# A change to a kernel

A Trainium2 kernel in raw Bass. Each change is traced through the code before it is run; then its result is given, and at the end why.

## The inputs

From the reference program:

~~~python
D_MODEL = 1024
BATCH = 1
SEQ = 128
DEPTH = 2
DEC_BATCH = 1
DEC_SEQ = 256
PAST_LEN = 128
GRID_W = 64
N_LAYERS_AB = (DEPTH + 1) // 2
N_LAYERS_C = DEPTH // 2
EPS = 1e-6
LRU_WIDTH = D_MODEL
LRU_BLOCKS = 8
LRU_C = 8.0
CONV_W = 4
CONV_PAD = (2, 1)
GDN_HEADS = 8
GDN_DK = 128
GDN_DV = 128
GDN_QKV = 2 * GDN_HEADS * GDN_DK + GDN_HEADS * GDN_DV
GDN_CHUNK = 64
GLA_HEADS = 4
GLA_DK = D_MODEL // 2 // GLA_HEADS
GLA_DV = D_MODEL // GLA_HEADS
GLA_RANK = 16
GLA_TAU = 16.0
GLA_CHUNK = 32
N_EXPERTS = 16
N_GROUPS = 4
TOP_K = 2
D_EXPERT = 512
AB_IN = 2 * LRU_WIDTH + GDN_QKV + GDN_HEADS * GDN_DV + 4 * GDN_HEADS
AB_MIX = LRU_WIDTH + GDN_HEADS * GDN_DV
C_IN = 2 * GLA_HEADS * GLA_DK + 2 * GLA_HEADS * GLA_DV + 2 * GLA_RANK
C_MIX = GLA_HEADS * GLA_DV
kernel_name = "hybrid_rglru_gdn_gla_moe_prefix_diffusion_step"
F32 = jnp.float32
~~~

The reference program's inputs, by name, type and shape:

~~~text
x_prompt: float32 [1, 128, 1024]
x_sample: float32 [1, 256, 1024]
state_lru: float32 [1, 1, 2, 1024]
state_gdn: float32 [1, 1, 2, 8, 128, 128]
state_gla: float32 [1, 1, 2, 4, 128, 256]
c: float32 [1, 1024]
c_ctx: float32 [1024]
ada_w: float32 [2, 1024, 6144]
ada_b: float32 [2, 6144]
norm1_g: float32 [2, 1024]
norm2_g: float32 [2, 1024]
final_norm_g: float32 [1024]
ab_w_in: float32 [1, 1024, 6176]
lru_conv_w: float32 [1, 4, 1024]
lru_conv_b: float32 [1, 1024]
lru_wa: float32 [1, 2, 8, 128, 128]
lru_ba: float32 [1, 2, 1024]
lru_wx: float32 [1, 2, 8, 128, 128]
lru_bx: float32 [1, 2, 1024]
lru_lam: float32 [1, 2, 1024]
gdn_conv_w: float32 [1, 4, 3072]
gdn_conv_b: float32 [1, 3072]
gdn_a_log: float32 [1, 2, 8]
gdn_dt_bias: float32 [1, 2, 8]
gdn_norm_g: float32 [1, 128]
ab_w_out: float32 [1, 2048, 1024]
gla_w_in: float32 [1, 1024, 3104]
gla_w2: float32 [1, 2, 16, 512]
gla_b2: float32 [1, 2, 512]
gla_norm_g: float32 [1, 256]
gla_w_out: float32 [1, 1024, 1024]
router_w: float32 [1024, 16]
router_b: float32 [16]
moe_w_gate: float32 [2, 16, 1024, 512]
moe_w_up: float32 [2, 16, 1024, 512]
moe_w_down: float32 [2, 16, 512, 1024]
~~~

## The kernel

This version passes the check below. Parts that the changes do not touch are left out, as marked.

~~~python
import concourse.bass as bass
from concourse import mybir
from contextlib import ExitStack
import numpy as np
P = 128
D = 1024
KD = D // P
T_PROMPT, T_SAMPLE = 128, 256
T = T_PROMPT + T_SAMPLE
NT = T // P
SEGS = ((0, 0, T_PROMPT), (1, T_PROMPT, T_SAMPLE))
GRID_W = 64
# ... lines 13 to 16 left out
DK = 128
E, DE = 16, 512
GLA_H, GLA_V = 4, 256
SUB = 32
SLOT = 2048
RING = 6
LEVELS = 7
CLAMP = 60.0
LRU_GATES = (4, 9, 14, 19)
LRU_FACTORS = tuple(b + 1 for b in LRU_GATES)
LRU_SCANS = tuple(b + 2 for b in LRU_GATES)
# ... lines 28 to 41 stand in the diff
        out[name] = (at, at + n)
        at += n
    return out, at
VC, NV = columns(_V)
CC, NCONST = columns(_C)
def constants():
    c = np.zeros((P, NCONST), np.float32)
    def put(name, a):
        c[:a.shape[0], CC[name][0]:CC[name][0] + a.shape[1]] = a
# ... lines 51 to 57 left out
    for d in range(2):
        for n in range(1, LEVELS):
            b = 2 ** n
            for col in range(64):
                first = (col // b) * 2 * b + (0 if d == 0 else b)
# ... lines 63 to 65 left out
    eh = np.zeros((P, H, 8))
    for h in range(H):
        eh[:, h, h] = eh[:, h, H + h] = 1.0
    put("ehead", eh.reshape(P, -1))
    put("sgn", np.repeat([1.0, -1.0], 64)[:, None])
    put("bwd", (np.arange(8) >= 4).astype(np.float32)[:, None])
# ... lines 72 to 77 stand in the diff
          ("moe1", 96)]
UNIT0, _n = {}, 0
for _name, _units in PHASES:
    UNIT0[_name] = _n
# ... lines 82 to 88 left out
def slot_bases():
    count, out = [0] * (2 * RING), {}
# ... lines 91 to 96 left out
BASE = slot_bases()
def build(nc, ws, vec, const, x_in, rw_in, tail_in, tail2_in, w2_in, lruw_in, s_gdn, s_gla, y_out, st_lru, st_gdn,
# ... lines 99 to 102 left out
    AX = mybir.AxisListType
    ctx = ExitStack()
    with ctx:
        def sb(name, shape):
            return ctx.enter_context(nc.sbuf_tensor(name, shape, F32))
        def sem(name):
            return ctx.enter_context(nc.semaphore(name))
        bank = [ctx.enter_context(nc.psum_tensor(f"bank{i}", [P, 512], F32)) for i in range(8)]
# ... lines 111 to 113 left out
        ring = sb("ring", [P, RING, SLOT])
        vecs = sb("vecs", [P, NV])
        cst = sb("cst", [P, NCONST])
# ... lines 117 to 124 stand in the diff
        def v(name, a=0, b=None):
            s, e = VC[name]
            return vecs[:, s + a:(e if b is None else s + b)]
        def cc(name, a=0, b=None, rows=P):
            s, e = CC[name]
            return cst[0:rows, s + a:(e if b is None else s + b)]
        ident, ones = cc("ident"), cc("ones").to_broadcast([P, P])
# ... lines 132 to 147 left out
        tk = carve(small)
# ... lines 149 to 162 left out
        tk = carve(work, WORK - 80)
        z1, z2, z3, z4 = tk(16), tk(16), tk(16), tk(16)
        sp = tk(16, 8, 2)
        slots = [ring[:, s, :] for s in range(RING)] + [work[:, s * SLOT:(s + 1) * SLOT] for s in range(RING)]
        normed, squares = mix[:, 0:KD, :], hT[:]
        tk = carve(work)
# ... lines 169 to 171 left out
        S = tk(2 * H * P, 2, H, P)
# ... lines 173 to 190 left out
        tk.at[0] = shared
# ... lines 192 to 199 left out
        tk.at[0] = shared
# ... lines 201 to 207 left out
        tk = carve(work, RING * SLOT)
        rt_s, rt_sel, rt_m, rt_a, rt_b, rt_o1, rt_o2, gates_ = (tk(48, 3, 16) for _ in range(8))
        rt_mx, rt_mn = tk(24, 12, 2), tk(24, 12, 2)
# ... lines 211 to 216 stand in the diff
        sg, hid, hidT = ([tk(DE) for _ in range(2)] for _ in range(3))
        assert tk.at[0] <= WORK, tk.at
        tk.at[0] = own
# ... lines 220 to 225 stand in the diff
        assert tk.at[0] <= WORK, tk.at
        htok = mix[:, KD:2 * KD, :].rearrange("p a b -> p (a b)").rearrange("p (t d) -> p t d", t=NT)
        accf = mix[:, 0:KD, :].rearrange("p a b -> p (a b)").rearrange("p (t d) -> p t d", t=NT)
        tk = carve(work)
# ... lines 230 to 327 left out
        gate_done = sem("gate_done")
        up_done = sem("up_done")
        sg_done = sem("sg_done")
        hid_done = sem("hid_done")
        htr_done = sem("htr_done")
        hidT_done = sem("hidT_done")
        down_done = sem("down_done")
# ... lines 335 to 361 left out
        routed = sem("routed")
        htok_read = sem("htok_read")
        x_scattered = sem("x_scattered")
        x_tok_loaded = [sem(f"x_tok{b}_loaded") for b in range(2)]
        y_tok_stored = [sem(f"y_tok{b}_stored") for b in range(2)]
        y_back = [sem(f"y_back{t}") for t in range(NT)]
        sel_done = sem("sel_done")
        x_turned = sem("x_turned")
        xg_read = sem("xg_read")
        p_y_read = sem("p_y_read")
        stored = sem("stored")
        loaded = [sem(f"slot{i}_loaded") for i in range(2 * RING)]
        free = [sem(f"slot{i}_free") for i in range(2 * RING)]
# ... lines 375 to 383 left out
        def bc3(a, n):
            return a.unsqueeze(2).to_broadcast([a.shape[0], a.shape[1], n])
        def bcm(a, n):
            return a.unsqueeze(1).to_broadcast([a.shape[0], n, a.shape[1]])
        @block.sync
        def _(sp):
# ... lines 390 to 392 left out
            def stream(phase, rounds, n_slots, step):
# ... lines 394 to 398 left out
                else:
                    for i in range(n_slots):
                        sp.wait_ge(free[i % RING], BASE[phase][i % RING] + 1 + i // RING)
                        sp.dma_start(slots[i % RING], ws[UNIT0[phase] + i]).then_inc(loaded[i % RING], 16)
# ... lines 403 to 405 left out
            with sp.Fori(0, HG) as g:
                def group_unit(i):
# ... lines 408 to 414 left out
                    sp.wait_ge(free[n], g * GROUP_USES[n] + (BASE["ab"][n] + 1 + i // RING))
                    sp.dma_start(slots[n], ws[unit]).then_inc(loaded[n], 16)
# ... lines 417 to 420 left out
                    sp.dma_start(st_gdn[g, d], S[:, d]).then_inc(state_saved, 16)
                sp.wait_ge(state_saved, g * 32 + 32)
                sp.dma_start(S, s_gdn[g]).then_inc(state_loaded, 16)
                for i in range(23, GROUP):
                    group_unit(i)
            zeros, blank = s_gla[GLA_H], x_slots[0:E * CAP].rearrange("(n p r) d -> n p (r d)", p=DK, r=8)
            for n in range(E // 8):
                for r in range(16):
                    sp.dma_start(blank[n, :, r * 512:(r + 1) * 512], zeros.rearrange("p a b -> p (a b)"))\
                        .then_inc(stored, 16)
            stream("about", 1, 8, 0)
            def stream_experts(layer):
                phase = f"moe{layer}"
                for i in range(2 * RING):
                    if i == RING:
# ... lines 436 to 445 stand in the diff
            sp.dma_start(tw2, tail2_in).then_inc(tail_loaded, 16)
            sp.dma_start(w2sb, w2_in).then_inc(tail_loaded, 16)
            sp.dma_start(gS2, s_gla[0]).then_inc(gs_loaded, 16)
            with sp.Fori(0, 2) as r:
                for i in range(RING):
                    sp.wait_ge(free[i], r + (BASE["gla"][i] + 1))
                    sp.dma_start(slots[i], ws[r * RING + (UNIT0["gla"] + i)]).then_inc(loaded[i], 16)
# ... lines 453 to 456 left out
            sp.wait_ge(gs_loaded, 16 * (GLA_H + 1))
            sp.wait_ge(gs_saved, 16 * (GLA_H + 1))
            stream_experts(1)
            for k in range(0, KD, 2):
                sp.wait_ge(y_ready, k // 2 + 1)
                sp.dma_start(y_out[:, k:k + 2, :], hT[:, k:k + 2, :]).then_inc(stored, 16)
            sp.wait_ge(stored, 16 * (2 * E + 1) + 16 * (KD // 2))
            sp.wait_ge(state_saved, 64)
        @block.tensor
        def _(pe):
            mm, tr = pe.matmul, pe.transpose
            for i in range(2 * RING):
                pe.sem_inc(free[i], 1)
# ... lines 470 to 481 left out
            for i in range(ADA_FIRST):
                n = i % RING
                pe.wait_ge(loaded[n], 16 * (1 + i // RING))
                modulate(n, bank[i // 2][:, (i % 2) * 256:(i % 2) * 256 + 256], range(KD)).then_inc(free[n], 1)
# ... lines 486 to 501 left out
            with pe.Fori(0, HG) as g:
# ... lines 503 to 518 left out
                def to_tokens(j):
# ... lines 520 to 522 left out
                    src = kT[:, j, :] if j < 4 else vT[j % 2]
# ... lines 524 to 580 left out
                for stp in range(NT):
# ... lines 582 to 655 left out
                    for x, c, q, bk in both:
                        pe.wait_ge(v_read, g * 6 + (q0 + x + 1))
                        for h in range(H):
                            dst = bk[2][:, h * P:(h + 1) * P]
# ... lines 660 to 674 left out
            for m in range(KD):
                n = m % RING
                pe.wait_ge(loaded[n], 16 * (BASE["about"][n] + 1 + m // RING))
# ... lines 678 to 680 left out
                for k in range(2 * KD):
                    last = mm(bank[m % 2][:, 0:T], w[:, k, :], mix[:, k, :], start=(k == 0), stop=(k == 2 * KD - 1))
                    if k == 0 and m:
                        last.then_inc(free[(m - 1) % RING], 1)
                last.then_inc(out_done, 1)
            mean_square(1, free[(KD - 1) % RING])
            def experts(layer):
                pe.wait_ge(h_ready, 2 * layer + 2)
                for t in range(NT):
                    for k in range(KD):
                        last = mm(bank[7][:, t * E:(t + 1) * E], hT[:, k, t * P:(t + 1) * P], rw[:, k, :],
                                  start=(k == 0), stop=(k == KD - 1))
                last.then_inc(router_done, 1)
                for t in range(NT):
                    for half in range(2):
                        for j in range(4):
# ... lines 697 to 703 stand in the diff
                           start=(u == 0), stop=(u == t))
                for t in range(NT):
                    last = mm(bank[7][:, 64 + NT * E:64 + (NT + 1) * E], ones, rt_m[:, t, :], start=(t == 0),
# ... lines 707 to 713 stand in the diff
                with pe.If(full >= 1):
                    dense(layer)
            def picked(layer):
                phase = f"moe{layer}"
                def gather(e, bk):
                    pe.wait_ge(sel_done, e + 1 + 7 * layer)
                    for half in range(2):
                        for m in range(4):
                            for t in range(NT):
                                f = 4 * half + m
# ... lines 724 to 765 stand in the diff
                            last = mm(bank[5 + half][:], hidT1[:, j * P:(j + 1) * P],
                                      w[:, j % 2, half * 512:(half + 1) * 512], start=(j == 0), stop=(j == 3))
# ... lines 768 to 784 stand in the diff
                for t in range(NT):
                    pe.wait_ge(y_back[t], 32 * (layer + 1))
                    for half in range(2):
                        for j in range(4):
                            m = 4 * half + j
                            dst = bank[2 * t + half][:, j * P:(j + 1) * P]
# ... lines 791 to 795 left out
                for signal in (gate_done, up_done, htr_done):
                    pe.sem_inc(signal, 32)
                pe.sem_inc(down_done, 16)
            def dense(layer):
                phase = f"moe{layer}"
                with pe.Fori(0, E // 2) as ep:
                    def turn(n):
                        pe.wait_ge(hid_done, ep * 6 + (n + 1) + 48 * layer)
                        for j in range(DE // P):
                            last = tr(bank[4][:, j * P:(j + 1) * P], hid[n % 2][:, j * P:(j + 1) * P], ident)
                        last.then_inc(htr_done, 1)
                    def down(n):
                        so, t = n // 3 * RING, n % 3
# ... lines 809 to 821 left out
                    for n in range(6):
                        so, t = n // 3 * RING, n % 3
# ... lines 824 to 950 left out
        def _(act):
# ... lines 952 to 982 left out
            with act.Fori(0, HG) as g:
# ... lines 984 to 1061 left out
                for stp in range(NT):
# ... lines 1063 to 1074 left out
                    for x in range(2):
                        q, bk = quad[x], bank[3 * x:3 * x + 3]
                        act.wait_ge(n_tr, g * 6 + (q0 + x + 1))
                        A(q["L"].rearrange("p a b -> p (a b)"), bk[2][:], ACT.Copy).then_inc(l_done, 1)
                    for lv in range(LEVELS - 1):
                        for x in range(2):
                            q, bk = quad[x], bank[3 * x:3 * x + 3]
                            act.wait_ge(u_tr, g * 36 + (q0 * 6 + 2 * lv + x + 1))
                            A(q["Tm"].rearrange("p a b -> p (a b)"), bk[0][:], ACT.Copy).then_inc(t_done, 1)
                    for x in range(2):
                        q, bk = quad[x], bank[3 * x:3 * x + 3]
                        act.wait_ge(vnew_done, g * 6 + (q0 + x + 1))
                        A(q["L"].rearrange("p a b -> p (a b)"), bk[1][:], ACT.Copy).then_inc(v_read, 1)
# ... lines 1088 to 1094 left out
            def experts(layer):
                act.wait_ge(router_done, 3 * layer + 1)
                A(rt_s.rearrange("p a b -> p (a b)"), bank[7][:, 0:NT * E], ACT.Sigmoid).then_inc(router_sig, 1)
                act.wait_ge(router_done, 3 * layer + 2)
                for t in range(NT):
# ... lines 1100 to 1163 stand in the diff
                    def turned(n):
                        act.wait_ge(htr_done, ep * 6 + (n + 1) + 48 * layer)
                        A(hidT[n % 2], bank[4][:], ACT.Copy).then_inc(hidT_done, 1)
                    for n in range(6):
                        act.wait_ge(gate_done, ep * 6 + (n + 1) + 48 * layer)
                        A(sg[n % 2], bank[n % 2][:], ACT.Silu).then_inc(sg_done, 1)
# ... lines 1170 to 1172 left out
                act.wait_ge(hidT_done, 48 + 48 * layer)
            def gla():
                act.wait_ge(tail_done, 2)
                A(lrT, bank[7][:, 0:T], ACT.Copy).then_inc(glr_copied, 1)
# ... lines 1177 to 1228 left out
        def _(pool):
            TT = pool.tensor_tensor
            pool.wait_ge(rows_ready, 1)
            with pool.Fori(0, HG) as g:
                pool.wait_ge(group_start, g + 1)
                for j in range(8):
# ... lines 1235 to 1237 left out
                    src = qT[:, j, :] if j < 4 else kT[:, j - 4, :]
                    TT(sqb[j % 2], src, src, ALU.mult).then_inc(sq_pool, 1)
                pool.wait_ge(sq_pool, g * 8 + 8)
                pool.sem_inc(half_pool, 1)
                pool.wait_ge(cols_exp, g + 1)
                for stp in range(NT):
                    chunk = (stp, (0, 2, 1)[stp])
                    q0 = stp * 2
                    for x in range(2):
# ... lines 1247 to 1250 left out
                        TT(q["kdec"], kTok[:, c], bc3(ecols[:, 3, c, 4 * x:4 * x + 4], P), ALU.mult)
                        TT(q["vb"], vTok[:, c], bc3(ecols[:, 1, c, 4 * x:4 * x + 4], P), ALU.mult)
                        pool.wait_ge(exp_done, g * 6 + (q0 + x + 1))
                        TT(q["QK"], q["QK"], Qs[:, c], ALU.mult)
                        TT(q["qe"], q["qe"], qT[:, :, c * P:(c + 1) * P], ALU.mult).then_inc(quad_pool, 1)
                pool.wait_ge(quad_pool, g * 6 + 6)
# ... lines 1257 to 1263 stand in the diff
                            x_slots, bass.IndirectOffsetOnAxis(ap=slot_ids[:, 2 * t + k:2 * t + k + 1], axis=0),
                            htok[:, t, :], None, bounds_check=E * CAP - 1, oob_is_err=False)\
                            .then_inc(x_scattered, 16)
# ... lines 1267 to 1273 stand in the diff
                            dst[:, t, :], None, y_slots,
                            bass.IndirectOffsetOnAxis(ap=slot_ids[:, 2 * t + k:2 * t + k + 1], axis=0),
                            bounds_check=E * CAP - 1, oob_is_err=False)\
                            .then_inc(y_back[t], 16)
            place_tokens(0)
            fetch_results(0)
            with pool.Fori(0, 2) as g:
                for hh in range(2):
# ... lines 1282 to 1296 left out
        def _(dve):
            V = nc.vector
            TT, TS, STT = V.tensor_tensor, V.tensor_scalar, V.scalar_tensor_tensor
# ... lines 1300 to 1323 left out
            def norm(n, permuted=False):
# ... lines 1325 to 1334 left out
                for k in range(KD):
                    for q, t0, tn in SEGS:
                        src, dst = normed[:, k, t0:t0 + tn], hT[:, k, t0:t0 + tn]
# ... lines 1338 to 1567 left out
            def route(layer):
# ... lines 1569 to 1591 left out
                for first, hot in ((True, rt_o1), (False, rt_o2)):
                    L(V.tensor_reduce(rt_k, rt_m, AX.X, ALU.max))
                    L(TT(rt_a, rt_m, bc3(rt_k, E), ALU.is_ge))
                    L(TT(rt_a, rt_a, bcm(cc("i16"), NT), ALU.mult))
                    L(V.tensor_reduce(rt_k, rt_a, AX.X, ALU.min))
                    L(TT(hot, bc3(rt_k, E), bcm(cc("i16"), NT), ALU.is_equal))
# ... lines 1598 to 1613 stand in the diff
                for k, hot in enumerate((rt_o1, rt_o2)):
                    L(TT(rt_b, rt_a, hot, ALU.mult))
                    L(V.tensor_reduce(rt_k, rt_b, AX.X, ALU.add))
                    last = V.tensor_copy(slot_ids[:, k::2], rt_k)
# ... lines 1618 to 1632 stand in the diff
                with dve.If(full >= 1):
                    dense(layer)
            def picked(layer):
                for e in range(2):
                    for t in range(NT):
                        last = TS(sel[e][:, t, :], places, rank[:, t, e:e + 1], None, ALU.is_equal)
                    last.then_inc(sel_done, 1)
                for k, hot in enumerate((rt_o1, rt_o2)):
                    TT(rt_b, gates_, hot, ALU.mult).then_inc(sel_done, 1)
                    dve.wait_ge(sel_done, 2 * k + 3 + 7 * layer)
                    V.tensor_reduce(rt_w[:, k, :], rt_b, AX.X, ALU.add).then_inc(sel_done, 1)
                    dve.wait_ge(sel_done, 2 * k + 4 + 7 * layer)
                for t in range(NT):
# ... lines 1646 to 1655 stand in the diff
                        for j in range(4):
                            m, q = 4 * half + j, min(t, 1)
                            xs = xT[:, m, t * P:(t + 1) * P]
                            last = STT(xs, bank[2 * t + half][:, j * P:(j + 1) * P], mod[layer][:, 40 + m, q:q + 1],
# ... lines 1660 to 1662 left out
                dve.sem_inc(hid_done, 32)
                dve.sem_inc(acc_done, 49)
            def dense(layer):
# ... lines 1666 to 1669 left out
                with dve.Fori(0, E // 2) as ep:
                    def add(n):
                        t = n % 3
                        dve.wait_ge(down_done, ep * 6 + (n + 1) + 48 * layer)
                        if t == 2:
                            dve.sem_inc(free[n // 3 * RING + 5], 1)
# ... lines 1676 to 1700 left out
            def gla():
# ... lines 1702 to 1711 left out
                for n in range(8):
                    for c in range(NT):
                        src, dst = gmin[:, n, c * P:(c + 1) * P], gabs[:, n, c * P:(c + 1) * P]
# ... lines 1715 to 1829 left out
    ws = np.concatenate([u for name, _ in PHASES for u in parts[name]])
# ... lines 1831 to 1834 left out
    def put(name, val):
        s, e = VC[name]
        vec[:val.shape[0], s:e] = val.reshape(val.shape[0], -1)
# ... lines 1838 to 1874 left out
    s_gla = np.zeros((GLA_H + 1, DK, 2, GLA_V), np.float32)
# ... lines 1876 to 1891 left out
~~~

## The check

Each version is built for the chip and then run in the instruction-level simulator with its race detector on. The run must end, and the outputs must be finite and agree with the reference within bounds. A version can fail by a data race, a semaphore race, a deadlock, NaN or inf, wrong values, a read of memory that it has not written, or a refusal by the build. The simulator fills memory that was never written with NaN and refuses most reads of bytes that still belong to an earlier tile.

## Change 1, to the kernel above

~~~diff
--- before.py
+++ after.py
@@ -28,14 +28,24 @@
 SUM_AT = tuple(range(6, 10)) + tuple(range(12, 16))
 SUM_LN = (11, 17)
 BIG = 1.0e30
-SMALL = 956 + 16 * 10 + 1024 + 16
-CAP = P
+SMALL = 956 + 16 * 5 + 1024 + 16
+CAP, NARROW = P, P // 2
+WIDE_AT = (0, 1, 3, 6, 9, 12)
+NARROW_AT = tuple(p for p in range(16) if p not in WIDE_AT)
+ORDER = WIDE_AT + NARROW_AT
+RANK_AT = tuple(ORDER.index(p) for p in range(16))
+def narrow_banks():
+    out = {}
+    for p in NARROW_AT:
+        out[p] = 3 if out.get(p - 1) == 7 else 7
+    return out
+NARROW_BANK = narrow_banks()
 _V = [("c", 16), ("ada_b", 96), ("n1", 16), ("n2", 16), ("nf", 8), ("lcw", 32), ("lcb", 8), ("lba", 16),
       ("lbx", 16), ("lam", 16), ("gcw", 96), ("gcb", 24), ("gng", 1), ("h0", 16), ("glb", 8), ("glg", 2),
       ("rb", 16), ("arow", 1), ("trow", 1)]
 _C = [("ident", 128), ("ones", 1), ("neg_strict", 256), ("neg_incl", 256), ("pair", 256),
       ("lev", 768), ("fold", 2), ("ehead", 32), ("sgn", 1), ("bwd", 1), ("eps", 1), ("neg1", 1), ("i16", 16),
-      ("i4", 4)]
+      ("i4", 4), ("first", 16), ("place", 16)]
 def columns(table):
     at, out = 0, {}
     for name, n in table:
@@ -72,6 +82,8 @@
     put("eps", np.full((P, 1), EPS))
     put("neg1", np.full((P, 1), -1.0))
     put("i16", np.tile(np.arange(16.0) - 1024.0, (P, 1)))
+    put("first", np.tile(15.0 - np.arange(16.0) + np.array([65536.0, 32768.0] + [0.0] * 14), (P, 1)))
+    put("place", np.tile(np.array(ORDER) - 1024.0, (P, 1)))
     put("i4", np.tile(np.arange(4.0) - 1024.0, (P, 1)))
     return c
 PHASES = [("ada0", 24), ("ab", 48), ("about", 8), ("moe0", 96), ("gla", 12), ("glaout", 4),
@@ -117,8 +129,9 @@
         rw = sb("rw", [P, KD, E])
         small = sb("small", [P, SMALL])
         WORK = 24190
-        flag = ctx.enter_context(nc.sbuf_tensor("flag", [P, 10], mybir.dt.int32))
+        flag = ctx.enter_context(nc.sbuf_tensor("flag", [P, 10 + E], mybir.dt.int32))
         slot_ids = flag[:, 4:10]
+        expert_at = flag[:, 10:10 + E]
         x_slots = nc.dram_tensor("x_slots", [E * CAP, D], F32)[:, :]
         y_slots = nc.dram_tensor("y_slots", [E * CAP, D], F32)[:, :]
         work = sb("work", [P, WORK])
@@ -211,6 +224,7 @@
         rt_t, rt_u, rt_g, rt_h = (tk(12) for _ in range(4))
         rt_k = tk(3)
         slot_base, rt_w = tk(E), tk(2 * NT, 2, NT)
+        ex_key, ex_rank, ex_ids, ex_cmp = tk(E), tk(E), tk(E), tk(E * E, E, E)
         rank = tk(3 * (E + 1), NT, E + 1)
         upper, places = tk(P), tk(CAP)
         own = tk.at[0]
@@ -220,6 +234,7 @@
         sel = [tk(NT * CAP, NT, CAP) for _ in range(2)]
         gate_diag = tk(2 * NT * P, 2 * NT, P)
         xg = [tk(KD * CAP, KD, CAP) for _ in range(2)]
+        xg_narrow = [x[:, 0:4, :].rearrange("p j (h t) -> p j h t", h=2) for x in xg]
         x_tok = [tk(D) for _ in range(2)]
         y_tok = [tk(D) for _ in range(2)]
         sg1, hid1, hidT1 = tk(DE), tk(DE), tk(DE)
@@ -436,10 +451,14 @@
                         sp.wait_ge(x_ready, 2 * layer + 1)
                     sp.wait_ge(free[i], BASE[phase][i] + 1)
                     sp.dma_start(slots[i], ws[UNIT0[phase] + i]).then_inc(loaded[i], 16)
-                with sp.Fori(1, E // 2) as r:
-                    for i in range(2 * RING):
-                        sp.wait_ge(free[i], r + (BASE[phase][i] + 1))
-                        sp.dma_start(slots[i], ws[r * (2 * RING) + (UNIT0[phase] + i)]).then_inc(loaded[i], 16)
+                sp.wait_ge(routed, 4 * layer + 4)
+                for p in range(2, E):
+                    so = p % 2 * RING
+                    expert = sp.value_load(expert_at[0:1, RANK_AT[p]:RANK_AT[p] + 1], min_val=0, max_val=E - 1)
+                    for i in (0, 2, 1, 3, 4, 5):
+                        sp.wait_ge(free[so + i], p // 2 + (BASE[phase][so + i] + 1))
+                        sp.dma_start(slots[so + i], ws[expert * RING + (UNIT0[phase] + i)])\
+                            .then_inc(loaded[so + i], 16)
             sp.dma_start(st_lru, lru_st).then_inc(stored, 16)
             stream_experts(0)
             sp.wait_ge(x_ready, 2)
@@ -697,7 +716,7 @@
                             last = tr(bank[2 * t + half][:, j * P:(j + 1) * P],
                                       hT[:, 4 * half + j, t * P:(t + 1) * P], ident)
                 last.then_inc(router_done, 1)
-                pe.wait_ge(routed, 3 * layer + 1)
+                pe.wait_ge(routed, 4 * layer + 1)
                 for t in range(NT):
                     for u in range(t + 1):
                         mm(bank[7][:, 64 + t * E:64 + (t + 1) * E], upper if u == t else ones, rt_m[:, u, :],
@@ -707,7 +726,7 @@
                               stop=(t == NT - 1))
                 last.then_inc(router_done, 1)
                 pe.wait_ge(htok_read, layer + 1)
-                pe.wait_ge(routed, 3 * layer + 2)
+                pe.wait_ge(routed, 4 * layer + 2)
                 full = pe.value_load(flag[0:1, 0:1])
                 with pe.If(full < 1):
                     picked(layer)
@@ -724,42 +743,53 @@
                                 last = mm(bk[half][:, m * CAP:(m + 1) * CAP], htok[:, t, f * P:(f + 1) * P],
                                           sel[e][:, t, :], start=(t == 0), stop=(t == NT - 1))
                         last.then_inc(x_turned, 1)
-                def project(n, ep, slot, out, done, slot_before):
+                def project_wide(p, kind, slot_behind):
+                    so = p % 2 * RING + 2 * kind
                     for k in range(KD):
-                        i = slot + k // 4
+                        i = so + k // 4
                         if k % 4 == 0:
-                            pe.wait_ge(loaded[i], ep * 16 + 16 * (BASE[phase][i] + 1))
+                            pe.wait_ge(loaded[i], p // 2 * 16 + 16 * (BASE[phase][i] + 1))
                         w = slots[i].rearrange("p (k f) -> p k f", k=4)
-                        last = mm(out[:], xg[n][:, k, :], w[:, k % 4, :], start=(k == 0), stop=(k == KD - 1))
-                        if k == 0 and slot_before is not None:
-                            last.then_inc(free[slot_before], 1)
+                        last = mm(bank[2 + kind][:], xg[p % 2][:, k, :], w[:, k % 4, :], start=(k == 0),
+                                  stop=(k == KD - 1))
+                        if k == 0 and slot_behind is not None:
+                            last.then_inc(free[slot_behind], 1)
                         if k == 3:
                             last.then_inc(free[i], 1)
-                    last.then_inc(done, 1)
-                def expert(ep, n, first=False, more_gate=True, more_x=True):
-                    so, nx = n * RING, (1 - n) * RING
-                    project(n, ep, so + 2, bank[3], up_done, so + 1 if first else nx + 5)
-                    if more_gate:
-                        pe.wait_ge(xg_read, ep * 4 + (2 * n + 4) + 32 * layer)
-                        pe.wait_ge(sg_done, ep * 2 + (n + 1) + 48 * layer)
-                        project(1 - n, ep + n, nx, bank[2], gate_done, so + 3)
-                    pe.wait_ge(hid_done, ep * 2 + (n + 1) + 48 * layer)
+                    last.then_inc((gate_done, up_done)[kind], 1)
+                def project_narrow(p, slot_behind):
+                    bk, x = bank[NARROW_BANK[p]], xg_narrow[p % 2]
+                    for k in range(KD):
+                        for kind in range(2):
+                            i = p % 2 * RING + 2 * kind + k // 4
+                            if k % 4 == 0:
+                                pe.wait_ge(loaded[i], p // 2 * 16 + 16 * (BASE[phase][i] + 1))
+                            w = slots[i].rearrange("p (k f) -> p k f", k=4)
+                            out = bk[NARROW:P] if kind == 0 else bk[0:NARROW]
+                            last = mm(out, x[:, k % 4, k // 4, :], w[:, k % 4, :], start=(k == 0), stop=(k == KD - 1))
+                            if k == 0 and kind == 0:
+                                last.then_inc(free[slot_behind], 1)
+                            if k == 3:
+                                last.then_inc(free[i], 1)
+                            if k == KD - 1:
+                                last.then_inc((gate_done, up_done)[kind], 1)
+                def turn_hidden(p, slots_behind):
+                    n = CAP if p in WIDE_AT else NARROW
+                    pe.wait_ge(hid_done, p + 1 + 48 * layer)
                     for j in range(DE // P):
-                        last = tr(bank[4][:, j * P:(j + 1) * P], hid1[:, j * P:(j + 1) * P], ident)
-                        if j == 0:
-                            last.then_inc(free[nx + 1 if more_gate else so + 3], 1)
+                        last = tr(bank[4][:, j * n:(j + 1) * n], hid1[0:n, j * P:(j + 1) * P], ident[0:n, 0:n])
+                        if j < len(slots_behind):
+                            last.then_inc(free[slots_behind[j]], 1)
                     last.then_inc(htr_done, 1)
-                    if more_x:
-                        pe.wait_ge(x_tok_loaded[n], ep * 16 + (16 + 112 * layer))
-                        for half in range(2):
-                            for j in range(4):
-                                last = tr(bank[half][:, j * P:(j + 1) * P],
-                                          x_tok[n][:, (4 * half + j) * P:(4 * half + j + 1) * P], ident)
-                            last.then_inc(x_turned, 1)
-                    for i in (4, 5):
-                        pe.wait_ge(loaded[so + i], ep * 16 + 16 * (BASE[phase][so + i] + 1))
-                    pe.wait_ge(hidT_done, ep * 2 + (n + 1) + 48 * layer)
-                    pe.wait_ge(p_y_read, ep * 4 + (2 * n + 1) + 33 * layer)
+                def turn_x(p):
+                    pe.wait_ge(x_tok_loaded[p % 2], (p // 2) * 32 + 224 * layer)
+                    for half in range(2 if p in WIDE_AT else 1):
+                        for j in range(4):
+                            last = tr(bank[half][:, j * P:(j + 1) * P],
+                                      x_tok[p % 2][:, (4 * half + j) * P:(4 * half + j + 1) * P], ident)
+                        last.then_inc(x_turned, 1 if p in WIDE_AT else 2)
+                def down_wide(p):
+                    so = p % 2 * RING
                     for half in range(2):
                         for j in range(DE // P):
                             w = slots[so + 4 + j // 2].rearrange("p (k d) -> p k d", k=2)
@@ -768,17 +798,48 @@
                             if half == 1 and j == 1:
                                 last.then_inc(free[so + 4], 1)
                         last.then_inc(down_done, 1)
+                def down_narrow(p):
+                    so = p % 2 * RING
+                    for j in range(DE // P):
+                        for half in range(2):
+                            w = slots[so + 4 + j // 2].rearrange("p (k d) -> p k d", k=2)
+                            last = mm(bank[5][half * NARROW:(half + 1) * NARROW], hidT1[:, j * NARROW:(j + 1) * NARROW],
+                                      w[:, j % 2, half * 512:(half + 1) * 512], start=(j == 0), stop=(j == 3))
+                            if half == 1 and j == 1:
+                                last.then_inc(free[so + 4], 1)
+                            if j == 3:
+                                last.then_inc(down_done, 1)
                 gather(0, bank[0:2])
                 gather(1, bank[5:7])
                 pe.wait_ge(xg_read, 2 + 32 * layer)
-                project(0, 0, 0, bank[2], gate_done, None)
-                expert(0, 0, first=True)
-                expert(0, 1)
-                with pe.Fori(1, E // 2 - 1) as ep:
-                    expert(ep, 0)
-                    expert(ep, 1)
-                expert(E // 2 - 1, 0, more_x=False)
-                expert(E // 2 - 1, 1, more_gate=False, more_x=False)
+                project_wide(0, 0, None)
+                for p in range(E):
+                    so, nx = p % 2 * RING, (p + 1) % 2 * RING
+                    behind = 1 if p == 0 else nx + 5
+                    if p in WIDE_AT:
+                        project_wide(p, 1, behind)
+                        behind = so + 3
+                    if p + 1 < E:
+                        pe.wait_ge(xg_read, 2 * p + 4 + 32 * layer)
+                        if p + 1 in WIDE_AT:
+                            pe.wait_ge(sg_done, p + 1 + 48 * layer)
+                            project_wide(p + 1, 0, behind)
+                            turn_hidden(p, (nx + 1,))
+                        else:
+                            project_narrow(p + 1, behind)
+                            turn_hidden(p, (nx + 1, nx + 3))
+                    else:
+                        turn_hidden(p, (behind,))
+                    if p + 2 < E:
+                        turn_x(p + 2)
+                    for i in (4, 5):
+                        pe.wait_ge(loaded[so + i], p // 2 * 16 + 16 * (BASE[phase][so + i] + 1))
+                    pe.wait_ge(hidT_done, p + 1 + 48 * layer)
+                    pe.wait_ge(p_y_read, 2 * p + 1 + 33 * layer)
+                    if p in WIDE_AT:
+                        down_wide(p)
+                    else:
+                        down_narrow(p)
                 pe.wait_ge(p_y_read, 2 * E + 1 + 33 * layer)
                 pe.sem_inc(free[RING + 5], 1)
                 pe.wait_ge(sel_done, 7 + 7 * layer)
@@ -1100,64 +1161,86 @@
                     for half in range(2):
                         last = A(htok[:, t, half * 512:(half + 1) * 512], bank[2 * t + half][:], ACT.Copy)
                 last.then_inc(htok_read, 1)
-                act.wait_ge(routed, 3 * layer + 2)
+                act.wait_ge(routed, 4 * layer + 2)
                 full = act.value_load(flag[0:1, 0:1])
                 with act.If(full < 1):
                     picked(layer)
                 with act.If(full >= 1):
                     dense(layer)
             def picked(layer):
-                def take_x(n, bk, count):
+                def take_x(p, bk):
+                    if p in WIDE_AT:
+                        for half in range(2):
+                            act.wait_ge(x_turned, 2 * p + half + 1 + 32 * layer)
+                            A(xg[p % 2][:, 4 * half:4 * half + 4, :].rearrange("p a b -> p (a b)"), bk[half][:],
+                              ACT.Copy).then_inc(xg_read, 1)
+                    else:
+                        act.wait_ge(x_turned, 2 * p + 2 + 32 * layer)
+                        A(xg[p % 2][:, 0:4, :].rearrange("p a b -> p (a b)"), bk[0][:], ACT.Copy)\
+                            .then_inc(xg_read, 2)
+                def load_x(p):
+                    n = p % 2
                     for half in range(2):
-                        act.wait_ge(x_turned, count + half + 32 * layer)
-                        A(xg[n][:, 4 * half:4 * half + 4, :].rearrange("p a b -> p (a b)"), bk[half][:], ACT.Copy)\
-                            .then_inc(xg_read, 1)
-                def load_x(n, e):
-                    act.dma_start(x_tok[n], x_rows[e]).then_inc(x_tok_loaded[n], 16)
-                def silu(count):
-                    act.wait_ge(gate_done, count + 48 * layer)
-                    A(sg1, bank[2][:], ACT.Silu).then_inc(sg_done, 1)
-                def expert(ep, n, more_gate=True, more_x=True, more_load=True):
-                    if more_gate:
-                        act.wait_ge(hid_done, ep * 2 + (n + 1) + 48 * layer)
-                        silu(ep * 2 + (n + 2))
-                    act.wait_ge(htr_done, ep * 2 + (n + 1) + 48 * layer)
-                    A(hidT1, bank[4][:], ACT.Copy).then_inc(hidT_done, 1)
-                    if more_x:
-                        take_x(n, bank[0:2], ep * 4 + (2 * n + 5))
-                    if more_load:
-                        load_x(n, ep * 2 + (n + 4))
-                    act.wait_ge(y_tok_stored[n], ep * 16 + (16 + 144 * layer))
+                        src = x_rows[RANK_AT[p]][:, half * 512:(half + 1) * 512]
+                        if p in WIDE_AT:
+                            act.dma_start(x_tok[n][:, half * 512:(half + 1) * 512], src).then_inc(x_tok_loaded[n], 16)
+                        else:
+                            act.dma_start(x_tok[n][half * NARROW:(half + 1) * NARROW, 0:512], src[0:NARROW])\
+                                .then_inc(x_tok_loaded[n], 16)
+                def silu(p):
+                    act.wait_ge(gate_done, p + 1 + 48 * layer)
+                    if p in WIDE_AT:
+                        A(sg1, bank[2][:], ACT.Silu).then_inc(sg_done, 1)
+                    else:
+                        A(sg1[0:NARROW], bank[NARROW_BANK[p]][NARROW:P], ACT.Silu).then_inc(sg_done, 1)
+                def store_y(p):
+                    n = p % 2
+                    act.wait_ge(y_tok_stored[n], p // 2 * 32 + (32 + 288 * layer))
+                    if p in WIDE_AT:
+                        for half in range(2):
+                            act.wait_ge(down_done, 2 * p + half + 1 + 48 * layer)
+                            A(y_tok[n][:, half * 512:(half + 1) * 512], bank[5 + half][:], ACT.Copy)\
+                                .then_inc(p_y_read, 1)
+                    else:
+                        act.wait_ge(down_done, 2 * p + 2 + 48 * layer)
+                        A(y_tok[n][:, 0:512], bank[5][:], ACT.Copy).then_inc(p_y_read, 2)
+                    act.wait_ge(p_y_read, 2 * p + 3 + 33 * layer)
                     for half in range(2):
-                        act.wait_ge(down_done, ep * 4 + (2 * n + half + 1) + 48 * layer)
-                        A(y_tok[n][:, half * 512:(half + 1) * 512], bank[5 + half][:], ACT.Copy)\
-                            .then_inc(p_y_read, 1)
-                    act.wait_ge(p_y_read, ep * 4 + (2 * n + 3) + 33 * layer)
-                    act.dma_start(y_rows[ep * 2 + n], y_tok[n]).then_inc(y_tok_stored[n], 16)
+                        dst = y_rows[RANK_AT[p]][:, half * 512:(half + 1) * 512]
+                        if p in WIDE_AT:
+                            act.dma_start(dst, y_tok[n][:, half * 512:(half + 1) * 512]).then_inc(y_tok_stored[n], 16)
+                        else:
+                            act.dma_start(dst[0:NARROW], y_tok[n][half * NARROW:(half + 1) * NARROW, 0:512])\
+                                .then_inc(y_tok_stored[n], 16)
                 x_rows = x_slots.rearrange("(e p) d -> e p d", p=CAP)
                 y_rows = y_slots.rearrange("(e p) d -> e p d", p=CAP)
                 act.sem_inc(p_y_read, 1)
                 for n in range(2):
-                    act.sem_inc(y_tok_stored[n], 16)
-                take_x(0, bank[0:2], 1)
-                take_x(1, bank[5:7], 3)
+                    act.sem_inc(y_tok_stored[n], 32)
+                take_x(0, bank[0:2])
+                take_x(1, bank[5:7])
                 act.wait_ge(x_scattered, 96 + 96 * layer)
-                for n in range(2):
-                    load_x(n, n + 2)
-                silu(1)
-                with act.Fori(0, E // 2 - 2) as ep:
-                    expert(ep, 0)
-                    expert(ep, 1)
-                for n in range(2):
-                    expert(E // 2 - 2, n, more_load=False)
-                expert(E // 2 - 1, 0, more_x=False, more_load=False)
-                expert(E // 2 - 1, 1, more_gate=False, more_x=False, more_load=False)
+                for p in range(2, 4):
+                    load_x(p)
+                silu(0)
+                for p in range(E):
+                    if p + 1 < E:
+                        act.wait_ge(hid_done, p + 1 + 48 * layer)
+                        silu(p + 1)
+                    act.wait_ge(htr_done, p + 1 + 48 * layer)
+                    n = 512 if p in WIDE_AT else 256
+                    A(hidT1[:, 0:n], bank[4][:, 0:n], ACT.Copy).then_inc(hidT_done, 1)
+                    if p + 2 < E:
+                        take_x(p + 2, bank[0:2])
+                    if p + 4 < E:
+                        load_x(p + 4)
+                    store_y(p)
                 act.sem_inc(sg_done, 32)
                 act.sem_inc(hidT_done, 32)
             def dense(layer):
                 for n in range(2):
-                    act.sem_inc(y_tok_stored[n], 144)
-                    act.sem_inc(x_tok_loaded[n], 112)
+                    act.sem_inc(y_tok_stored[n], 288)
+                    act.sem_inc(x_tok_loaded[n], 224)
                 act.sem_inc(xg_read, 32)
                 act.sem_inc(p_y_read, 33)
                 with act.Fori(0, E // 2) as ep:
@@ -1257,7 +1340,7 @@
             def place_tokens(layer):
                 pool.wait_ge(stored, 16 * (2 * E + 1))
                 pool.wait_ge(htok_read, layer + 1)
-                pool.wait_ge(routed, 3 * layer + 3)
+                pool.wait_ge(routed, 4 * layer + 3)
                 for t in range(NT):
                     for k in range(2):
                         pool.indirect_dma_start(
@@ -1267,7 +1350,7 @@
             def fetch_results(layer):
                 pool.wait_ge(x_scattered, 96 + 96 * layer)
                 for b in range(2):
-                    pool.wait_ge(y_tok_stored[b], 144 * (layer + 1))
+                    pool.wait_ge(y_tok_stored[b], 288 * (layer + 1))
                 for t in range(NT):
                     for k, dst in enumerate((accf, htok)):
                         pool.indirect_dma_start(
@@ -1598,16 +1681,23 @@
                     if first:
                         L(STT(flat(rt_m), flat(hot), -2.0 * BIG, flat(rt_m), ALU.mult, ALU.add))
                 TT(rt_m, rt_o1, rt_o2, ALU.add).then_inc(routed, 1)
-                dve.wait_ge(routed, 3 * layer + 1)
+                dve.wait_ge(routed, 4 * layer + 1)
                 L(TT(rt_a, rt_m, rt_s, ALU.mult))
                 L(V.tensor_reduce(rt_k, rt_a, AX.X, ALU.add))
                 L(V.reciprocal(rt_k, rt_k))
                 L(TT(gates_, rt_a, bc3(rt_k, E), ALU.mult))
                 dve.wait_ge(router_done, 3 * layer + 3)
                 L(TT(rank[:, :, 0:E], bank[7][:, 64:64 + NT * E].rearrange("p (t e) -> p t e", t=NT), rt_m, ALU.mult))
-                L(V.tensor_reduce(rt_k[:, 0:1], bank[7][:, 64 + NT * E:64 + (NT + 1) * E], AX.X, ALU.max))
-                TS(flag[:, 0:1], rt_k[:, 0:1], CAP + 0.5, None, ALU.is_ge).then_inc(routed, 1)
-                dve.wait_ge(routed, 3 * layer + 2)
+                counts = bank[7][:, 64 + NT * E:64 + (NT + 1) * E]
+                L(STT(ex_key, counts, 16.0, cc("first"), ALU.mult, ALU.add))
+                L(TT(ex_cmp, bcm(ex_key, E), bc3(ex_key, E), ALU.is_gt))
+                L(V.tensor_reduce(ex_rank, ex_cmp, AX.X, ALU.add))
+                L(TS(ex_key, ex_rank, len(WIDE_AT) - 0.5, float(NARROW - CAP), ALU.is_le, ALU.mult))
+                L(TT(ex_key, counts, ex_key, ALU.add))
+                L(V.tensor_reduce(rt_k[:, 0:1], ex_key, AX.X, ALU.max))
+                TS(flag[:, 0:1], rt_k[:, 0:1], NARROW + 0.5, None, ALU.is_ge).then_inc(routed, 1)
+                L(TS(slot_base, ex_rank, float(CAP), -1.0, ALU.mult, ALU.add))
+                dve.wait_ge(routed, 4 * layer + 2)
                 L(TS(rt_b, rank[:, :, 0:E], CAP + 0.5, float(E * CAP), ALU.is_ge, ALU.mult))
                 L(TT(rt_a, rank[:, :, 0:E], rt_b, ALU.add))
                 L(TT(rt_a, rt_a, bcm(slot_base, NT), ALU.add))
@@ -1618,15 +1708,26 @@
                     if k == 0:
                         L(last)
                 last.then_inc(routed, 1)
-                dve.wait_ge(routed, 3 * layer + 3)
+                dve.wait_ge(routed, 4 * layer + 3)
+            def order_experts(layer):
+                i16 = cc("i16")
+                L = line
+                L(TT(ex_cmp, bcm(ex_rank, E), bc3(ex_ids, E), ALU.is_equal))
+                L(TT(ex_cmp, ex_cmp, bcm(i16, E), ALU.mult))
+                L(V.tensor_reduce(ex_key, ex_cmp, AX.X, ALU.min))
+                L(TT(ex_key, ex_key, cc("place"), ALU.subtract))
+                L(TS(rt_k[:, 1:2], rt_k[:, 0:1], NARROW + 0.5, None, ALU.is_lt))
+                L(STT(ex_key, ex_key, rt_k[:, 1:2], cc("place"), ALU.mult, ALU.add))
+                TS(expert_at, ex_key, 1024.0, None, ALU.add).then_inc(routed, 1)
+                dve.wait_ge(routed, 4 * layer + 4)
             def experts(layer):
                 dve.wait_ge(h_ready, 2 * layer + 2)
+                TS(ex_ids, cc("i16"), 1024.0, None, ALU.add)
                 TS(upper, cc("neg_incl", 0, P), -1.0, None, ALU.is_ge)
                 V.memset(rank, 0.0)
-                TS(slot_base, cc("i16"), float(CAP), float(1024 * CAP - 1), ALU.mult, ALU.add)
                 line(V.tensor_tensor_scan(places, ones, ones, 0.0, ALU.mult, ALU.add))
                 route(layer)
-                dve.wait_ge(routed, 3 * layer + 2)
+                order_experts(layer)
                 full = dve.value_load(flag[0:1, 0:1])
                 with dve.If(full < 1):
                     picked(layer)
@@ -1646,10 +1747,14 @@
                     for k in range(2):
                         last = TS(gate_diag[:, 2 * t + k, :], ident, rt_w[:, k, t:t + 1], None, ALU.mult)
                 last.then_inc(sel_done, 1)
-                with dve.Fori(0, E) as e:
-                    dve.wait_ge(sg_done, e + 1 + 48 * layer)
-                    dve.wait_ge(up_done, e + 1 + 48 * layer)
-                    TT(hid1, bank[3][:], sg1, ALU.mult).then_inc(hid_done, 1)
+                for p in range(E):
+                    dve.wait_ge(sg_done, p + 1 + 48 * layer)
+                    dve.wait_ge(up_done, p + 1 + 48 * layer)
+                    if p in WIDE_AT:
+                        TT(hid1, bank[3][:], sg1, ALU.mult).then_inc(hid_done, 1)
+                    else:
+                        TT(hid1[0:NARROW], bank[NARROW_BANK[p]][0:NARROW], sg1[0:NARROW], ALU.mult)\
+                            .then_inc(hid_done, 1)
                 for t in range(NT):
                     for half in range(2):
                         dve.wait_ge(acc_tr, 2 * t + half + 1 + 6 * layer)
~~~

### Trace

1. Hunks in order.
- Constants: `SMALL` loses 80 words; `NARROW`=64, `WIDE_AT`, `ORDER`, `RANK_AT`, `NARROW_BANK`; constant columns `first` and `place`.
- `flag` grows by 16 int32 columns, `expert_at` = columns 10 to 25. `ex_key`, `ex_rank`, `ex_ids`, `ex_cmp` and `xg_narrow` are added.
- Sync: weight streaming goes by position, with a `value_load` of `expert_at` after `routed`.
- PE: `routed` counts go from 3 to 4 per layer. Wide and narrow projections use banks 2, 3 and 7; down projections use bank 5 or 5/6.
- ACT: take, load, silu and store run per position, and the `x_tok_loaded`/`y_tok_stored` totals double.
- Pool: new thresholds only.
- DVE: expert ranking, a new flag, `slot_base` from rank, `order_experts`, and a hid loop by position.

2. Tables. Narrow positions are 2, 4, 5, 7, 8, 10, 11, 13, 14, 15. `ORDER` is (0,1,3,6,9,12,2,4,...), so `RANK_AT[0]`=0, `RANK_AT[1]`=1, `RANK_AT[2]`=6, `RANK_AT[3]`=2. Banks: 2→7, 4→7, 5→3, 7→7, 8→3, 10→7, 11→3, 13→7, 14→3, 15→7.

3. Space. The rank arrays add 16+16+16+256 = 304 words before `own`; the `small` carve lines are left out. `xg_narrow` is a view: its four 128-column rows per half fit `xg`. No total can be formed for `small`.

4. Sync counts. `expert_at` is written by `TS(expert_at, ...)`, the fourth `routed` increment of a layer, and sync waits `4 * layer + 4` before the loads, so the bytes are written. Positions 2 to 15 fill each slot seven times after the first, with `free` threshold `p // 2 + BASE + 1`: 1 more for p=2, 7 more for p=15. PE waits `p // 2 * 16 + 16 * (BASE + 1)`, which matches. Experts 0 and 1 are fetched before routing; `first` adds 65536 and 32768 to them, while 16 times a count is at most 6144, so their ranks are 0 and 1. This closes.

5. Can narrow gate and up matmuls clear each other's bits? Gate goes to partitions 64:128 and up to 0:64 of the bank. The Trainium skill's PSUM page has `first_mm` clear only the quadrants written, so the groups are independent. ACT may read quadrants 2 and 3 while PE finishes the up half in quadrants 0 and 1; the same page measures different quadrants of one bank as clean.

6. Bank reuse. Narrow 5 in bank 3 is issued at iteration p=4, after `turn_hidden(3)` waited `hid_done` 4, so the wide up result of 3 has been read. Up for 6 follows `turn_hidden(5)`, which waits `hid_done` 6. Narrow 15 in bank 7 follows the read of 13. Bank 7 at p=2 was last read by DVE for `counts`, before `routed` +2, on which PE waits. This closes.

7. ACT counts. `load_x` adds 32 per position; p=2, 4, ..., 14 give 7*32 = 224, and `turn_x(2)` waits 32, `turn_x(14)` waits 224. `y_tok_stored`: 32 + 8*32 = 288; `store_y` waits 32 at p=0 and 256 at p=15. `x_turned` gains 2 each, 32 in all, and `take_x(p+2)` follows `htr_done` p+1, issued after both projections of p, so `xg` is not overwritten early. `sg1` is rewritten only after `hid_done` p+1. No count is off.

8. Narrow layout. `x_tok` rows 64:128 hold features 512 up for the same 64 tokens. The transpose of chunk j gives columns (h, t), and `x[:, k % 4, k // 4, :]` picks feature block k. The down output puts half 1 on partitions 64:128 and the store returns it to columns 512 up. Correct.

9. Ranking. `ex_cmp[a, b] = key[b] > key[a]`, summed over b, is the rank. `ex_key` then becomes count minus 64 for ranks 0 to 5, and `L(V.tensor_reduce(rt_k[:, 0:1], ex_key, AX.X, ALU.max))` puts the worst load in `rt_k[:, 0:1]`. The flag is taken from it. Slot ids become rank*128 + place - 1.

10. Who owns `rt_k[:, 0:1]` when `order_experts` reads it? It does `L(TS(rt_k[:, 1:2], rt_k[:, 0:1], NARROW + 0.5, None, ALU.is_lt))` after `route(layer)` returned. Between the max and this read, `route` runs, for k = 0 and 1, `L(V.tensor_reduce(rt_k, rt_b, AX.X, ALU.add))`, then `V.tensor_copy(slot_ids[:, k::2], rt_k)`. `rt_k` is `tk(3)`, so this reduce overwrites column 0. At the read it holds the slot id of token p's second choice in tile 0, not the maximum.

11. Consequence on partition 0, which sync reads. If token 0's second expert has rank r, the value is at least 128*r. For r ≥ 1 it exceeds 64.5 and `is_lt` gives 0. Then `ex_key = (key - place) * 0 + place`, and `expert_at` is `ORDER`. Sync at position p loads `ORDER[RANK_AT[p]]` = expert p. But `load_x` reads `x_rows[RANK_AT[p]]`, filled with the tokens of the expert whose rank is `RANK_AT[p]`. At p=3 the tokens are those of the most loaded expert after 0 and 1, while the weights are expert 3's. Only if the second choice is expert 0, whose slot for token 0 is 0, does the value come out 1.

12. Does the branch hide this? `full` comes from the flag, written from the true maximum before the overwrite. With `full` 0 the picked path runs on the identity weight order and gives finite, wrong products. With `full` 1 the dense path wants exactly identity order and would be right. 768 assignments over 16 experts average 48, so six experts up to 128 and ten up to 64 make the picked path the likely one. Sorted order equal to identity order in both layers is not to be expected.

13. Ordering of these ops: each is in `L`, or waits on `routed`, so the stale meaning of `rt_k` is a program fault and not a race. The memory is written and the indices stay within 0 to 15, so no bounds or NaN failure comes from it.

14. Weighing: the handshakes traced close. The overwritten `rt_k[:, 0:1]` is met on every schedule and sends the wrong experts' weights to most positions. The forecast is finite outputs that miss the reference, unless the data takes the dense path in both layers.

Verdict before the run: it gives wrong values (chance of passing: 8 in 100).

### Result

The version failed with a data race.

~~~text
RaceCondition: Single-core race (core 0)
WRITE(work) without proper synchronization with prior op READ(work) which is PE instruction #2578, but this WRITE is only synchronized with PE instructions through #2577.
Prior Instruction I-4470 :  PE Matmult wait:S[hid_done]>=2 out=[dt.float32@bank4_set:[[512, 128], [1, 128]]] in=[dt.float32@cst_set:[[1755, 128], [1, 128]], dt.float32@work_set+21596:[[24190, 128], [1, 128]]] start_tensor_calc=True stop_tensor_calc=True is_transpose=True tile_size=(128, 128) tile_position=(0, 0)  update:S[slot1_free]++1
Current Instruction I-10605 : DVE TensorTensor wait:S[up_done]>=3 out=[dt.float32@work_set+21596:[[24190, 64], [1, 512]]] in=[dt.float32@bank7_set:[[512, 64], [1, 512]], dt.float32@work_set+21084:[[24190, 64], [1, 512]]] op=AluOpType.mult  update:S[hid_done]++1
~~~

## Trying a fix

The DVE product for position 2 (`up_done`>=3) writes `hid1` at work+21596 while PE #2578, the first transpose of `turn_hidden(1)` (`hid_done`>=2, frees slot 1), may still read it. Change 1 issues `project_narrow(p + 1, behind)` before `turn_hidden(p, ...)`, so `up_done` for p+1 precedes the transposes of p. Before, and still at wide positions, up came after them. Every narrow position, 2 to 15, has this slip; DVE must wait for `htr_done` p. Waiting there keeps the PE order, which moving `turn_hidden` would change. Step 10's fault is separate and also real: `rt_k[:, 0:1]` holds a slot id when `order_experts` tests it. `ex_key` still holds the adjusted counts on entry, so the maximum can be taken again there.

~~~diff
--- before.py
+++ after.py
@@ -1713,4 +1713,5 @@
                 i16 = cc("i16")
                 L = line
+                L(V.tensor_reduce(rt_k[:, 0:1], ex_key, AX.X, ALU.max))
                 L(TT(ex_cmp, bcm(ex_rank, E), bc3(ex_ids, E), ALU.is_equal))
                 L(TT(ex_cmp, ex_cmp, bcm(i16, E), ALU.mult))
@@ -1754,4 +1755,5 @@
                         TT(hid1, bank[3][:], sg1, ALU.mult).then_inc(hid_done, 1)
                     else:
+                        dve.wait_ge(htr_done, p + 48 * layer)
                         TT(hid1[0:NARROW], bank[NARROW_BANK[p]][0:NARROW], sg1[0:NARROW], ALU.mult)\
                             .then_inc(hid_done, 1)
~~~

`htr_done` reaches p + 48 * layer when `turn_hidden(p - 1)` ends, which needs only `hid_done` p, already given, so no cycle arises. The next increment needs the product behind the wait, so the count is safe, and 16 + 32 per layer makes 48. The second edit takes the maximum before `ex_key` is overwritten and needs no space. Left-out carve lines, or another race hidden by the early stop, remain the risk; the other printed handoffs close. Chance of passing: 82 in 100.

The patched version passed the check.

The run confirms that both edits together remove the race and bring the outputs within bounds; the patched version was not run on a chip. The wait cures the race, giving up overlap between a narrow product and the previous transposes, which single-buffered `hid1` requires. The `rt_k` edit was not tested alone. "needs only `hid_done` p" is incomplete: PE first passes `xg_read` and `loaded` waits, which `up_done` already covers.

## Why change 1 failed

The rule is the checker's: a write needs a wait that covers earlier reads on another engine. Before the change, program order on PE gave it; the Trainium skill's TensorE page has matmuls complete in program order, so `up_done` implied the transposes. The overview page calls unsynchronised access to the same memory a real hazard, so a chip could transpose new values in place of old. How often is not run.

The trace in hindsight. No step asked when `hid1` may be overwritten. Step 6 followed the PSUM banks through `turn_hidden`, and step 7 cleared `xg` and `sg1`, ending "No count is off"; step 14 then declared "The handshakes traced close". The counts do agree, but `up_done` no longer implies what it did for a wide position. Listing PE's order for p=1, `project_narrow(2)` then `turn_hidden(1)`, beside the DVE waits on `sg_done` and `up_done` would have shown the unordered write.

Steps 9 to 12 found a second fault that the printed code supports. The patched version takes the maximum again from `ex_key`, so it does not have that fault. What the fault alone does to the outputs is not run, since the race came first and both were mended in one patch. Step 14 ranked it first, having missed the race. Step 13 rightly called it no race. Step 12 says that with `full` 1 the dense path would be right, which misses step 11's exception: if token 0's second choice is expert 0, `is_lt` gives 1 whatever `full` is, and `expert_at` is the sorted order instead of the identity order. Step 3 misdescribes `xg_narrow`: `x[:, 0:4, :]` is four 128-column rows for both halves together, each row split into two blocks of 64 columns. Its conclusion that the view fits `xg` still holds.

To carry over. When a change moves a producer's signalling instruction ahead of an older read of a single-buffered tile on the same engine, check that the overwrite is still ordered after that read. The order may come from a signal of the read itself, or of a later compute instruction on an engine that completes in order, and it may pass through another engine's wait and signal.
